# A change to a kernel

A Trainium2 kernel in Tile for eight cores. Each change is traced through the code before it is run; then its result is given, and at the end why.

## The inputs

From the reference program:

~~~python
D_MODEL = 1024
BATCH = 1
SEQ = 256
DEPTH = 2
MIX_A = 512
SGU_GROUPS = 4
SGU_DG = MIX_A // SGU_GROUPS
CHUNK = 128
N_Q_HEADS = 8
N_KV_HEADS = 2
HEAD_DIM = 64
GQ = N_Q_HEADS // N_KV_HEADS
MIX_B = N_Q_HEADS * HEAD_DIM
MIX_WIDTH = MIX_A + MIX_B
WINDOW = 128
BLOCK = 128
N_BUCKETS = 32
MAX_DISTANCE = 128
D_FF = 2816
IN_COLS = 2 * MIX_A + MIX_B + 2 * N_KV_HEADS * HEAD_DIM
EPS = 1e-6
NEG_INF = -1e30
kernel_name = "hybrid_sgu_swa_macaron_encoder"
_drawn_inputs = setup_float32
def setup_float32(seed: int = 0) -> dict:
    key = jax.random.key(0)
    ks = jax.random.split(key, 20)
    f = jnp.float32
    nrm = lambda k, shape, scale: jax.random.normal(k, shape, f) * scale
    gain = lambda k, shape: 1.0 + 0.05 * jax.random.normal(k, shape, f)
    return {
        "x": jax.random.normal(ks[0], (BATCH, SEQ, D_MODEL), f),
        "ffn1_norm": gain(ks[1], (DEPTH, D_MODEL)),
        "ffn1_w_in": nrm(ks[2], (DEPTH, D_MODEL, 2 * D_FF), D_MODEL ** -0.5),
        "ffn1_w_out": nrm(ks[3], (DEPTH, D_FF, D_MODEL), D_FF ** -0.5),
        "mix_norm": gain(ks[4], (DEPTH, D_MODEL)),
        "w_mix_in": nrm(ks[5], (DEPTH, D_MODEL, IN_COLS), D_MODEL ** -0.5),
        "sgu_norm": gain(ks[6], (DEPTH, MIX_A)),
        "sgu_w": nrm(ks[7], (DEPTH, SGU_GROUPS, CHUNK, CHUNK), 0.5 * CHUNK ** -0.5),
        "sgu_b": gain(ks[8], (DEPTH, SGU_GROUPS, CHUNK)),
        "q_norm": gain(ks[9], (DEPTH, HEAD_DIM)),
        "k_norm": gain(ks[10], (DEPTH, HEAD_DIM)),
        "sink": nrm(ks[11], (DEPTH, N_Q_HEADS), 0.5),
        "rel_bias": nrm(ks[12], (N_BUCKETS, N_Q_HEADS), 0.5),
        "w_mix_out": nrm(ks[13], (DEPTH, MIX_WIDTH, D_MODEL), MIX_WIDTH ** -0.5),
        "ffn2_norm": gain(ks[14], (DEPTH, D_MODEL)),
        "ffn2_w_in": nrm(ks[15], (DEPTH, D_MODEL, 2 * D_FF), D_MODEL ** -0.5),
        "ffn2_w_out": nrm(ks[16], (DEPTH, D_FF, D_MODEL), D_FF ** -0.5),
    }
def setup_float32(seed=0):
    import zlib
    import numpy as np
    out = dict(_drawn_inputs(seed))
    spreads = {}
    factors = {'sgu_norm': 3.929, 'q_norm': 8.0, 'k_norm': 8.0, 'sink': 8.0}
    for name, (base, spread) in spreads.items():
        noise = np.random.default_rng([zlib.crc32(name.encode()), seed]).standard_normal(out[name].shape)
        drawn = base * np.exp(spread * noise) if base else spread * noise
        out[name] = __import__('jax').numpy.asarray(drawn.astype(out[name].dtype))
    for name, factor in factors.items():
        out[name] = (out[name] * factor).astype(out[name].dtype)
    return out
def setup_inputs():
    return {k: jnp.asarray(v).astype(jnp.bfloat16) for k, v in setup_float32(0).items()}
~~~

## The kernel

This version passes the check below.

~~~python
import math
import ml_dtypes
import numpy as np
from concourse import mybir
import concourse.bass as bass
BF = mybir.dt.bfloat16
HF = mybir.dt.float16
F32 = mybir.dt.float32
A = mybir.AluOpType
AF = mybir.ActivationFunctionType
AX = mybir.AxisListType
ET = mybir.EngineType
G8 = [list(range(8))]
ALL = ("core_a", "core_b", "hbm")
D = 1024
EPS = 1e-6
GC = math.sqrt(2.0 / math.pi)
EHI = float(ml_dtypes.bfloat16(EPS / D))
ELO = float(ml_dtypes.bfloat16(EPS / D - EHI))
FF = ((1, 0), (2, 0), (1, 1), (2, 1))
def input_shard_spec():
    return {
        "ffn1_w_out": (None, ALL, None),
        "w_mix_out": (None, None, ALL),
        "mix_norm": (None, ALL),
        "ffn2_norm": (None, ALL),
        "sgu_norm": (None, ALL),
        "sgu_w": (None, ("core_a", "core_b"), None, None),
        "sgu_b": (None, ("core_a", "core_b"), None),
        "sink": (None, ALL),
        "rel_bias": (None, ALL),
    }
def _bucket(rel):
    nb, max_dist = 16, 128
    ret = (rel > 0).astype(np.int32) * nb
    n = np.abs(rel)
    me = nb // 2
    large = me + (np.log(np.maximum(n, 1).astype(np.float32) / me) / math.log(max_dist / me) * (nb - me)).astype(np.int32)
    large = np.minimum(large, nb - 1)
    return ret + np.where(n < me, n, large).astype(np.int32)
def _consts():
    c = np.zeros((33, 512), np.float32)
    t = np.arange(512) - 255
    b = _bucket(t)
    ok = np.abs(t) <= 128
    for i in range(512):
        c[b[i] if ok[i] else 32, i] = 1.0
    return c.astype(ml_dtypes.bfloat16)
def kernel(tc, ins, outs):
    nc = tc.nc
    PE, V, S, P = nc.tensor, nc.vector, nc.scalar, nc.gpsimd
    x, out = ins["x"], outs[0]
    const_d = nc.inline_tensor(_consts(), name="k_consts")
    vskew = nc.dram_tensor("vskew", [128, 512], BF, kind="Internal")
    with (
        tc.sbuf_pool(name="wp", bufs=1) as wp,
        tc.sbuf_pool(name="rp", bufs=1) as rp,
        tc.sbuf_pool(name="sb", bufs=1) as sb,
        tc.sbuf_pool(name="sb2", bufs=2) as sb2,
        tc.psum_pool(name="ps", bufs=1) as ps,
    ):
        pid = nc.sync.partition_id()
        ra = {s: [rp.tile([128, 8, 128], HF, name=f"ra{s}{h}") for h in range(2)] for s in (0, 2, 3)}
        rcs = {s: [rp.tile([64, 8, 128], HF, name=f"rcs{s}{h}") for h in range(2)] for s in (1, 4)}
        rca = {s: [rp.tile([64, 8, 128], HF, name=f"rca{s}{h}") for h in range(2)] for s in (1, 4)}
        rh = [[rp.tile([(128, 128, 96)[k], 8, 128], HF, name=f"rh{k}{h}") for h in range(2)] for k in range(3)]
        rg = [[rp.tile([128, 8, 128], HF if s < 5 else BF, name=f"rg{s}{h}") for h in range(2)] for s in range(6)]
        rs = [[rp.tile([8, 128], BF, name=f"rs{s}{h}") for h in range(2)] for s in range(5)]
        shared = [t[:] for grp in (*ra.values(), *rcs.values(), *rca.values(), *rh, *rg, *rs) for t in grp]
        cst = wp.tile([33, 512], BF, name="cst")
        ident = wp.tile([128, 128], BF, name="ident")
        identh = wp.tile([128, 128], HF, name="identh")
        idhalf = wp.tile([128, 128], HF, name="idhalf")
        identf = wp.tile([128, 128], F32, name="identf")
        ident2 = wp.tile([128, 128], F32, name="ident2")
        ones = wp.tile([128, 128], BF, name="ones")
        onesh = wp.tile([128, 64], HF, name="onesh")
        blk = wp.tile([128, 128], BF, name="blk")
        ehi = wp.tile([8, 128], BF, name="ehi")
        elo = wp.tile([8, 128], BF, name="elo")
        eps1 = wp.tile([128, 1], F32, name="eps1")
        eps2 = wp.tile([128, 1], F32, name="eps2")
        xa = [wp.tile([128, 1024], BF, name=f"xa{h}") for h in range(2)]
        xo = [wp.tile([128, 128], BF, name=f"xo{h}") for h in range(2)]
        grow = wp.tile([13, 128], BF, name="grow")
        gcol = wp.tile([128, 13], F32, name="gcol")
        wg, wu, wo = {}, {}, {}
        for f, l in FF:
            wg[f, l] = wp.tile([128, 8, 352], BF, name=f"wg{f}{l}")
            wu[f, l] = wp.tile([128, 8, 352], BF, name=f"wu{f}{l}")
            wo[f, l] = wp.tile([128, 3, 1024] if (f, l) != (2, 1) else [128, 3, 8, 128], BF, name=f"wo{f}{l}")
        wm = [wp.tile([128, 8, 384], BF, name=f"wm{l}") for l in range(2)]
        wmo = [wp.tile([64, 2, 8, 128], BF, name=f"wmo{l}") for l in range(2)]
        wsn = wp.tile([128, 2, 128], BF, name="wsn")
        wsT = [wp.tile([128, 128], BF, name=f"wsT{l}") for l in range(2)]
        brow = wp.tile([1, 2, 128], BF, name="brow")
        gqr = wp.tile([2, 64], BF, name="gqr")
        gkr = wp.tile([2, 64], BF, name="gkr")
        gqk2 = wp.tile([2, 2, 64], F32, name="gqk2")
        gqkc = wp.tile([128, 2], F32, name="gqkc")
        gs = wp.tile([128, 2, 64], BF, name="gs")
        snk = wp.tile([128, 2], BF, name="snk")
        relc = wp.tile([33, 1], BF, name="relc")
        bias = [[wp.tile([128, 258], BF, name=f"bias{l}{h}") for h in range(2)] for l in range(2)]
        vb16 = wp.tile([128, 512], BF, name="vb16")
        wz = vb16
        zz = [wp.tile([128, 256], HF, name=f"zz{h}") for h in range(2)]
        mk = wp.tile([1, 1], F32, name="mk")
        wq = []
        def pbank(shape, dt, name, tag):
            n = 2048 // (4 if dt == F32 else 2)
            t = ps.tile([128, n], dt, name=name, tag=tag)
            v = t[0 : shape[0], 0 : math.prod(shape[1:])]
            return v if len(shape) == 2 else v.rearrange("p (a b) -> p a b", b=shape[2])
        def dep(a, b):
            tc.add_manual_dep(a.ins, b.ins.name, mybir.DependencyInfo(mybir.DependencyClass.Sync, mybir.DependencyReason.DATA), reason="pace")
        def release(us, inst=None):
            while wq and us >= wq[0][0] - 0.05:
                c, fn = wq.pop(0)
                us -= c
                i = fn()
                if inst is not None:
                    dep(i, inst)
        def ld_in(f, l):
            w = ins[f"ffn{f}_w_in"][l, :, :]
            def one(t, o, c):
                return 1.08, lambda: nc.sync.dma_start(out=t[f, l][:, 4 * c : 4 * c + 4, :], in_=w[512 * c : 512 * c + 512, bass.ds(pid * 352 + o, 352)].rearrange("(r p) c -> p r c", p=128))
            wq.extend([one(wg, 0, 0), one(wg, 0, 1), one(wu, 2816, 0), one(wu, 2816, 1)])
        def ld_out(f, l):
            w = ins[f"ffn{f}_w_out"][l, :, :]
            t = wo[f, l]
            for k in range(3):
                n = (128, 128, 96)[k]
                if (f, l) == (2, 1):
                    s = w[:, bass.ds(pid * 128, 128)].rearrange("(r q) d -> r q d", q=352)[:, 128 * k : 128 * k + n, :].rearrange("r p d -> p r d")
                    for c in range(2):
                        wq.append((0.73, lambda s=s, n=n, k=k, c=c: nc.sync.dma_start(out=t[0:n, k, 4 * c : 4 * c + 4, :], in_=s[:, 4 * c : 4 * c + 4, :])))
                else:
                    s = w[128 * k : 128 * k + n, :] if f == 1 else w[bass.ds(pid * 352 + 128 * k, n), :]
                    wq.append((0.75, lambda s=s, n=n, k=k: nc.sync.dma_start(out=t[0:n, k, :], in_=s)))
        def ld_mix(l):
            w = ins["w_mix_in"][l, :, :]
            offs = [1024 + 64 * pid, 1536 + 64 * (pid // 4), 64 * pid, 512 + 64 * pid, 576 + 64 * pid - 128 * (pid % 2), 1664 + 64 * (pid // 4)]
            def one(i, o):
                return 0.73, lambda: nc.sync.dma_start(out=wm[l][:, :, 64 * i : 64 * i + 64], in_=w[:, bass.ds(o, 64)].rearrange("(r p) c -> p r c", p=128))
            wq.extend(one(i, o) for i, o in enumerate(offs))
            v = ins["w_mix_out"][l, :, :]
            for i in range(2):
                wq.append((0.73, lambda i=i: nc.sync.dma_start(out=wmo[l][:, i, :, :], in_=v[512 * i : 512 * i + 512, :].rearrange("(r p) d -> p r d", p=64))))
        with tc.manual_schedule(engines={ET.PE, ET.DVE, ET.Activation, ET.Pool, ET.SP}):
            ld_in(1, 0)
            ld_out(1, 0)
            ld_mix(0)
            for f, l in ((2, 0), (1, 1)):
                ld_in(f, l)
                ld_out(f, l)
            ld_mix(1)
            ld_in(2, 1)
            ld_out(2, 1)
            S.dma_start(out=xa[0][:], in_=x[0, 0:128, :])
            S.dma_start(out=grow[0:8, :], in_=ins["ffn1_norm"][0, :].rearrange("(s p) -> s p", p=128))
            S.preload_act_table_set("natural_log_exp_and_others")
            release(1.08)
            nc.sync.dma_start(out=xa[1][:], in_=x[0, 128:256, :])
            release(3.3)
            release(2.3)
            for h in range(2):
                nc.sync.dma_start(out=xo[h][:], in_=x[0, 128 * h : 128 * h + 128, bass.ds(pid * 128, 128)])
            nc.sync.dma_start(out=grow[8:9, :], in_=ins["ffn1_norm"][1:2, bass.ds(pid * 128, 128)])
            nc.sync.dma_start(out=wsn[:], in_=ins["sgu_w"][:, 0, :, :].rearrange("l p q -> p l q"))
            P.memset(identf[:], 0.0)
            P.affine_select(out=identf[:], in_=identf[:], compare_op=A.not_equal, fill=1.0, base=0, pattern=[[-1, 128]], channel_multiplier=1)
            P.dma_start(out=cst[:], in_=const_d[:, :])
            P.dma_start(out=relc[0:32, :], in_=ins["rel_bias"][:, :])
            P.dma_start(out=grow[9:11, :], in_=ins["mix_norm"][:, :])
            P.dma_start(out=grow[11:13, :], in_=ins["ffn2_norm"][:, :])
            P.dma_start(out=gqr[:], in_=ins["q_norm"][:, :])
            P.dma_start(out=gkr[:], in_=ins["k_norm"][:, :])
            V.memset(wz[:], 0.0)
            V.memset(ones[:], 1.0)
            V.memset(onesh[:], 1.0)
            V.memset(eps1[:], EPS)
            V.memset(eps2[:], EPS * EPS)
            V.memset(relc[32:33, :], -1.0e30)
            V.tensor_copy(ident[:], identf[:])
            V.memset(blk[:], 0.0)
            V.memset(blk[0:64, 0:64], 1.0 / 64)
            V.memset(blk[64:128, 64:128], 1.0 / 64)
            V.memset(ehi[:], EHI)
            V.memset(elo[:], ELO)
            for h in range(2):
                V.memset(zz[h][:, 128:256], 0.0)
            V.tensor_copy(identh[:], identf[:])
            P.tensor_scalar(out=ident2[:], in0=identf[:], scalar1=2.0, scalar2=None, op0=A.mult)
            V.tensor_scalar(out=idhalf[:], in0=identf[:], scalar1=0.5, scalar2=None, op0=A.mult)
            with tc.collective(replica_groups=G8, shared_outs=shared, sems=len(shared)) as cc:
                sem_i = [0]
                def xchg(dst, src, **kw):
                    s = cc.sems[sem_i[0]]
                    sem_i[0] += 1
                    inc = cc.remote_dma_broadcast_einops(dst, src, remote_sem=s, **kw)
                    cc.wait_inc(s, inc, acquire=[dst])
                def a2a(dst, src):
                    xchg(dst[:], src[:], rearrange="R p S f -> S p R f")
                def mark():
                    return P.memset(mk[:], 0.0)
                def ag(dst, src, pat="R p f -> S p R f"):
                    xchg(dst[:], src[:], repeat=pat)
                xin, rows, ss0 = [None, None], [None, None], [None, None]
                xold, xg = [None, None], [None, None]
                xin0 = [wp.tile([128, 8, 128], HF, name=f"xin0{h}") for h in range(2)]
                def init_half(h):
                    pts = [pbank([128, 4, 128], BF, name=f"pt{h}{c}", tag=(("o0", "o1"), ("t", "u2"))[h][c]) for c in range(2)]
                    if h == 0:
                        pgc = pbank([128, 8], BF, name="pgc", tag="st")
                        PE.transpose(pgc[:], grow[0:8, :], ident[0:8, 0:8])
                        V.tensor_copy(gcol[:, 0:8], pgc[:])
                    for r in range(8):
                        PE.transpose(pts[r // 4][:, r % 4, :], xa[h][:, 128 * r : 128 * r + 128], ident[:])
                    sq = sb.tile([128, 1024], BF, name="sq0", tag=f"po{h}")
                    ss0[h] = sb.tile([128, 1], F32, name="ss0", tag=f"ss0{h}")
                    S.activation(sq[:], xa[h][:], AF.Square, accum_out=ss0[h][:])
                    for c in range(2):
                        V.tensor_tensor(out=xin0[h][:, 4 * c : 4 * c + 4, :], in0=pts[c][:], in1=gcol[:, 4 * c : 4 * c + 4].unsqueeze(2).to_broadcast([128, 4, 128]), op=A.mult)
                    xin[h] = xin0[h]
                pend = [[], []]
                def warm(tag, n, c=512):
                    t = pbank([128, 512], F32, name="warm", tag=tag)
                    for _ in range(n):
                        PE.matmul(t[:, 0:c], ident[:], wz[:, 0:c], start=True, stop=True)
                NEXT = {9: 11, 11: 8, 8: 10, 10: 12}
                def flush(h, n=9):
                    for _ in range(n):
                        if pend[h]:
                            pend[h].pop(0)()
                def bc_mm(h, o):
                    if rows[h] is None:
                        PE.matmul(o, ss0[h][:].to_broadcast([128, 128]), identf[:], start=True, stop=True)
                    else:
                        PE.matmul(o, ones[0:8, :], rows[h][:], start=True, stop=True)
                def rstd1(src, name, scale, eps):
                    t = sb.tile([128, src.shape[-1]], F32, name="ln" + name, tag="ln" + name)
                    S.activation(t[:], src, AF.Ln, scale=scale, bias=eps[:])
                    return t
                def rstd2(o, t):
                    S.activation(o, t[:], AF.Exp, scale=-0.5)
                def rstd(o, src, name, scale, eps):
                    rstd2(o, rstd1(src, name, scale, eps))
                def ffn_norm(h):
                    pbc = pbank([128, 128], F32, name="pbc", tag="st")
                    bc_mm(h, pbc[:])
                    ibc = sb2.tile([128, 128], HF, name="ibc", tag=f"ibc{h}")
                    rstd(ibc[:], pbc[:], "bc", 1.0 / D, eps1)
                    return ibc
                def ffn_in(h, f, l, mid=lambda n: None, ibc=None, send=None):
                    xi, g_w, u_w = xin[h], wg[f, l], wu[f, l]
                    cols = [(0, 128), (128, 256), (256, 352)]
                    pg = pbank([128, 2, 128], F32, name="pg", tag="g")
                    pg2 = pbank([96, 128], F32, name="pg2", tag="t")
                    pu0 = pbank([128, 128], F32, name="pu0", tag="u" if send else "o1")
                    pu1 = pbank([128, 128], F32, name="pu1", tag="red" if send else "u")
                    pu2 = pbank([96, 128], F32, name="pu2", tag="u2")
                    def mm(o, w, c, rr=range(8)):
                        for r in rr:
                            PE.matmul(o, w[:, r, c[0] : c[1]], xi[:, r, :], start=(r == 0), stop=(r == 7))
                    pgs = (pg[:, 0, :], pg[:, 1, :], pg2[:])
                    pus = (pu0[:], pu1[:], pu2[:])
                    mm(pg[:, 0, :], g_w, cols[0])
                    if late:
                        flush(1 - h, 1)
                        ibc = ffn_norm(h)
                        late.pop()
                        flush(1 - h, 2)
                    mm(pg[:, 1, :], g_w, cols[1], range(4))
                    if ibc is None:
                        ibc = ffn_norm(h)
                    mm(pg[:, 1, :], g_w, cols[1], range(4, 8))
                    mm(pg2[:], g_w, cols[2])
                    if len(pend[1 - h]) == 1:
                        flush(1 - h)
                    mm(pu0[:], u_w, cols[0])
                    mm(pu1[:], u_w, cols[1])
                    if len(pend[1 - h]) == 4:
                        flush(1 - h, 1)
                    mm(pu2[:], u_w, cols[2])
                    return chain(pgs, pus, ibc, mid, send)()
                def chain(pgs, pus, ibc, mid=None, send=None):
                    gg = sb2.tile([128, 3, 128], HF, name="gg", tag="gg")
                    ee = sb.tile([128, 3, 128], F32, name="ee", tag="ee")
                    sl = sb2.tile([128, 3, 128], HF, name="sl", tag="sl")
                    uu = sb.tile([128, 3, 128], HF, name="uu", tag="uu")
                    hh = sb2.tile([128, 3, 128], HF, name="hh", tag="hh")
                    rn = (128, 128, 96)
                    def at(t, i):
                        return t[0 : rn[i], i, :]
                    def e(i):
                        S.activation(at(ee, i), at(gg, i), AF.Exp, scale=-1.0)
                    def n(i):
                        S.activation(at(ee, i), at(ee, i), AF.Ln, bias=1.0)
                    def g(i):
                        S.activation(at(sl, i), at(ee, i), AF.Exp, scale=-1.0)
                    def u(i):
                        V.tensor_tensor(out=at(uu, i), in0=pus[i], in1=ibc[0 : rn[i], :], op=A.mult)
                    def w(i):
                        V.tensor_tensor(out=at(sl, i), in0=at(sl, i), in1=at(gg, i), op=A.mult)
                    def o(i):
                        V.tensor_tensor(out=at(hh, i), in0=at(sl, i), in1=at(uu, i), op=A.mult)
                        if send:
                            send(i, at(hh, i))
                    for i in range(3):
                        V.tensor_tensor(out=at(gg, i), in0=pgs[i], in1=ibc[0 : rn[i], :], op=A.mult)
                    for fn, i in ((e, 0), (e, 1), (n, 0), (n, 1), (g, 0), (g, 1), (e, 2), (n, 2), (g, 2)):
                        fn(i)
                    def second():
                        for fn, i in ((w, 0), (w, 1), (w, 2), (u, 0), (o, 0), (u, 1), (o, 1), (u, 2), (o, 2)) if mid is None else ((u, 0), (u, 1), (w, 0), (w, 1), (o, 0), (mid, 3), (o, 1), (u, 2), (w, 2), (mid, 2), (o, 2)):
                            fn(i)
                        return hh
                    return second
                def ffn_out(h, f, l, st, mid):
                    hh = hhs[h]
                    w = wo[f, l]
                    o0 = pbank([128, 4, 128], F32, name="o0", tag="o0")
                    o1 = pbank([128, 4, 128], F32, name="o1", tag="o1")
                    for k in range(3):
                        n = (128, 128, 96)[k]
                        for d in range(8):
                            if d == 4:
                                mid(k)
                            o = (o0, o1)[d // 4]
                            PE.matmul(o[:, d % 4, :], w[0:n, k, 128 * d : 128 * d + 128], hh[0:n, k, :], start=(k == 0 and d % 4 == 0), stop=(k == 2 and d % 4 == 3))
                    po = sb.tile([128, 8, 128], HF, name="po", tag=f"po{h}")
                    V.tensor_copy(po[:, 0:4, :], o0[:])
                    S.activation(po[:, 4:8, :], o1[:], AF.Copy)
                    a2a(ra[st][h], po)
                    release(2.0 if h and st in (0, 3) else 2.9, mark())
                def finish_half(h, st, red, gi):
                    xs = sb.tile([128, 128], HF, name="xs", tag=f"xs{h}")
                    V.scalar_tensor_tensor(out=xs[:], in0=red[:], scalar=gcol[:, gi : gi + 1], in1=xg[h][:], op0=A.mult, op1=A.add)
                    ag(rg[st][h], xs)
                    if (st, h) in ((2, 0), (2, 1), (3, 0)):
                        release(0.75, mark())
                def next_x(h, red):
                    xn = sb2.tile([128, 128], F32, name="xn", tag=f"xold{h}")
                    V.tensor_tensor(out=xn[:], in0=red[:], in1=xold[h][:], op=A.add)
                    sq = sb.tile([128, 128], BF, name="sq", tag=f"sq{h}")
                    S.activation(sq[:], xn[:], AF.Square)
                    xold[h] = xn
                    return sq
                def stats(h, st, sq, gi):
                    xn = xold[h]
                    prow = pbank([1, 128], F32, name="prow", tag="st")
                    PE.matmul(prow[:], ones[:, 0:1], sq[:], start=True, stop=True)
                    row = sb.tile([1, 128], BF, name="row", tag=f"row{h}")
                    S.activation(row[:], prow[:], AF.Copy)
                    ag(rs[st][h], row, "R p f -> S (R p) f")
                    if h == 1 and st in (0, 1, 3, 4):
                        release(4.8 if st in (0, 3) else 3.8, mark())
                    if h == 0 and st in (1, 4):
                        release(1.1, mark())
                    if gi != 12:
                        ng = NEXT[gi]
                        xg[h] = sb2.tile([128, 128], F32, name="xgn", tag=f"xg{h}")
                        P.tensor_scalar(out=xg[h][:], in0=xn[:], scalar1=gcol[:, ng : ng + 1], scalar2=None, op0=A.mult)
                    xin[h], rows[h] = rg[st][h], rs[st][h]
                def reduce_to_next(h, st, gi):
                    box = []
                    def part1():
                        red = pbank([128, 128], F32, name="red", tag="red")
                        for s in range(8):
                            PE.matmul(red[:], idhalf[:], ra[st][h][:, s, :], start=(s == 0), stop=(s == 7))
                        box.append(red)
                    return [part1, lambda: finish_half(h, st, box[0], gi), lambda: box.append(next_x(h, box[0])), lambda: stats(h, st, box[1], gi)]
                hhs = [None, None]
                late = []
                def do_first(f, l, st, gi):
                    cols = [(0, 128), (128, 256), (256, 352)]
                    bank, ibc, ch = {}, [None, None], [None, None]
                    for h in range(2):
                        for t in range(2):
                            bank[h, t] = None
                    def view(h, t):
                        return [bank[h, t][0 : c[1] - c[0], k, :] for k, c in enumerate(cols)]
                    def part(h, t, c):
                        w = (wg, wu)[t][f, l]
                        if c == 0:
                            bank[h, t] = pbank([128, 3, 128], F32, name=f"f{h}{t}", tag=("g", "u", "t")[2 * h + t])
                        v = view(h, t)
                        for k in (0, 2, 1):
                            for r in range(4 * c, 4 * c + 4):
                                PE.matmul(v[k], w[:, r, cols[k][0] : cols[k][1]], xin[h][:, r, :], start=(k == 0 and r == 0), stop=(k == 1 and r == 7))
                    def first(h):
                        ch[h] = chain(view(h, 0), view(h, 1), ibc[h])
                    part(0, 0, 0)
                    init_half(1)
                    ibc[0] = ffn_norm(0)
                    part(0, 0, 1)
                    part(1, 0, 0)
                    part(0, 1, 0)
                    first(0)
                    setup_res()
                    part(0, 1, 1)
                    hhs[0] = ch[0]()
                    part(1, 0, 1)
                    ibc[1] = ffn_norm(1)
                    pu = [pbank([c[1] - c[0], 128], F32, name="pu", tag=t) for c, t in zip(cols, ("g", "u", "u2"))]
                    ch[1] = chain(view(1, 0), [p[:] for p in pu], ibc[1])
                    ffn_out(0, f, l, st, lambda k: None)
                    for p, c in zip(pu, cols):
                        for r in range(8):
                            PE.matmul(p[:], wu[f, l][:, r, c[0] : c[1]], xin[1][:, r, :], start=(r == 0), stop=(r == 7))
                    pend[0] = reduce_to_next(0, st, gi)
                    hhs[1] = ch[1]()
                    rest_a()
                    rest_b()
                    ffn_out(1, f, l, st, lambda k: None)
                    setup_g()
                    pend[1] = reduce_to_next(1, st, gi)
                def do_ffn(f, l, st, gi):
                    for h in range(2):
                        flush(h)
                        hhs[h] = ffn_in(h, f, l, lambda n: flush(1 - h, 1) if len(pend[1 - h]) == n else None)
                        ffn_out(h, f, l, st, lambda k: flush(1 - h) if k == 2 else None)
                        pend[h] = reduce_to_next(h, st, gi)
                def do_last():
                    f, l, st = 2, 1, 5
                    w = wo[f, l]
                    fin = [None, None]
                    bcs = [None, None]
                    for h in range(2):
                        flush(h)
                        if bcs[h] is None:
                            bcs[h] = ffn_norm(h) if h else None
                        ffn_in(h, f, l, ibc=bcs[h], send=lambda i, t, h=h: xchg(rh[i][h][:], t, repeat="R p f -> S p R f"))
                        if h == 0:
                            bcs[1] = ffn_norm(1)
                        fin[h] = pbank([128, 128], F32, name="fin", tag=("o0", "o1")[h])
                        PE.matmul(fin[h][:], xold[h][:], ident2[:], start=True, stop=False)
                    for h in range(2):
                        red = fin[h]
                        for k in range(3):
                            for r in range(8):
                                PE.matmul(red[:], rh[k][h][:, r, :], w[0 : (128, 128, 96)[k], k, r, :], start=False, stop=(k == 2 and r == 7))
                        xs = sb.tile([128, 128], BF, name="xsf", tag=f"xsf{h}")
                        ev = V.tensor_scalar(out=xs[:], in0=red[:], scalar1=0.5, scalar2=None, op0=A.mult)
                        ag(rg[st][h], xs)
                    for h in range(2):
                        i = nc.sync.dma_start(out=out[0, 128 * h : 128 * h + 128, :], in_=rg[st][h][:].rearrange("p a b -> p (a b)"))
                        if h == 0:
                            dep(i, ev)
                def do_mix(l, st, gi):
                    pqk, pz, pzu, pss, sm, sqk, qkT, vbt, iv, ibc, pexp, den, psc, red = ([None] * 2 for _ in range(14))
                    tt, sg, yy, rv = ([None] * 2 for _ in range(4))
                    V_ = (128, slice(0, 128))
                    U_ = (64, slice(128, 256))
                    VU = (128, slice(0, 256))
                    def head_mm(h, i):
                        if i:
                            bc_mm(h, sm[h][:, 0:128])
                        else:
                            PE.matmul(sm[h][:, 128:129], rows[h][:], ones[0:8, 0:1], start=True, stop=True)
                    lns = [[None, None], [None, None]]
                    def head_ln(h, i):
                        c = (slice(128, 129), slice(0, 128))[i]
                        lns[h][i] = rstd1(sm[h][:, c], ("iv", "bc")[i] + str(h), 1.0 / D, eps1)
                    def head_ex(h, i):
                        if i:
                            ibc[h] = sb.tile([128, 128], HF, name="ibcm", tag=f"ibc{h}")
                            rstd2(ibc[h][:], lns[h][1])
                        else:
                            iv[h] = sb.tile([128, 1], F32, name="iv", tag=f"iv{h}")
                            rstd2(iv[h][:], lns[h][0])
                    def pqk_mm(h):
                        pqk[h] = pbank([128, 128], F32, name="pqk", tag=("g", "u")[h])
                        pz[h] = pbank([128, 192], F32, name="pz", tag=("u2", "t")[h])
                        pzu[h] = pbank([64, 128], F32, name="pzu", tag=("t", "u2")[h])
                        sm[h] = pbank([128, 132], F32, name="sm", tag=("o0", "o1")[h])
                        pss[h] = pbank([128, 128], F32, name="pss", tag=("o1", "o0")[h])
                        for r in range(8):
                            PE.matmul(pqk[h][:, 0:128], wm[l][:, r, 0:128], xin[h][:, r, :], start=(r == 0), stop=(r == 7))
                        sqk[h] = sb.tile([128, 128], BF, name="sqk", tag=f"sqk{h}")
                        S.activation(sqk[h][:], pqk[h][:, 0:128], AF.Square)
                    def pss_mm(h, i):
                        q = pss[h]
                        if i:
                            PE.matmul(q[:], blk[:], sqk[h][:], start=False, stop=True)
                        else:
                            PE.matmul(q[:], ehi[:], rows[h][:], start=True, stop=False)
                            PE.matmul(q[:], elo[:], rows[h][:], start=False, stop=False)
                    def pz_mm(h, c):
                        for r in range(4 * c, 4 * c + 4):
                            PE.matmul(pz[h][:, 0:192], xin[h][:, r, :], wm[l][:, r, 192:384], start=(r == 0), stop=(r == 7))
                    def pzu_mm(h, c):
                        for r in range(4 * c, 4 * c + 4):
                            PE.matmul(pzu[h][:], wm[l][:, r, 128:192], xin[h][:, r, :], start=(r == 0), stop=(r == 7))
                    rqk = [None, None]
                    nms = [None, None]
                    def nrm(h):
                        rqk[h] = sb.tile([128, 128], F32, name="rqk", tag=f"rqk{h}")
                        rstd(rqk[h][:], pss[h][:], f"qk{h}", 1.0, eps2)
                    def qk(h):
                        qkT[h] = sb.tile([64, 2, 128], HF, name="qkT", tag=f"qkT{h}")
                        V.scalar_tensor_tensor(out=qkT[h][:, 1, :], in0=pqk[h][64:128, 0:128], scalar=gqkc[64:128, l : l + 1], in1=rqk[h][64:128, :], op0=A.mult, op1=A.mult)
                        V.tensor_tensor(out=qkT[h][:, 0, :], in0=pqk[h][0:64, 0:128], in1=rqk[h][0:64, :], op=A.mult)
                    def zv(h):
                        V.tensor_scalar(out=zz[h][:, 0:128], in0=pz[h][:, 0:128], scalar1=iv[h][:], scalar2=None, op0=A.mult)
                        tt[h] = sb.tile([128, 256], F32, name="z2", tag=f"z2{h}")
                        sg[h] = sb.tile([128, 256], HF, name="sg", tag=f"sg{h}")
                        yy[h] = sb.tile([128, 256], HF, name="y", tag=f"y{h}")
                    def zu(h):
                        V.tensor_tensor(out=zz[h][0:64, 128:256], in0=pzu[h][:], in1=ibc[h][0:64, :], op=A.mult)
                    def vb(h):
                        vbt[h] = sb.tile([128, 64], HF, name="vbt", tag=f"vbt{h}")
                        S.activation(vbt[h][:], pz[h][:, 128:192], AF.Copy, scale=iv[h][:])
                    def z2(h, p):
                        n, c = p
                        S.activation(tt[h][0:n, c], zz[h][0:n, c], AF.Square, scale=math.sqrt(0.044715))
                    def z3(h, p, E=V):
                        n, c = p
                        E.scalar_tensor_tensor(out=tt[h][0:n, c], in0=tt[h][0:n, c], scalar=1.0, in1=zz[h][0:n, c], op0=A.add, op1=A.mult)
                    def e1(h, p):
                        n, c = p
                        S.activation(tt[h][0:n, c], tt[h][0:n, c], AF.Exp, scale=-2.0 * GC)
                    def e2(h, p):
                        n, c = p
                        S.activation(tt[h][0:n, c], tt[h][0:n, c], AF.Ln, bias=1.0)
                    def e3(h, p):
                        n, c = p
                        S.activation(sg[h][0:n, c], tt[h][0:n, c], AF.Exp, scale=-1.0)
                    def gl(h, p, E=V):
                        n, c = p
                        E.tensor_tensor(out=yy[h][0:n, c], in0=sg[h][0:n, c], in1=zz[h][0:n, c], op=A.mult)
                    ssvs, vns = [None] * 2, [None] * 2
                    def ssv(h):
                        y = yy[h]
                        ssvs[h] = sb.tile([128, 1], F32, name="ssv", tag=f"ssv{h}")
                        junk = sb.tile([128, 128], BF, name="junk", tag="junk")
                        V.scalar_tensor_tensor(out=junk[:], in0=y[:, 0:128], scalar=1.0, in1=y[:, 0:128], op0=A.mult, op1=A.mult, accum_out=ssvs[h][:])
                    def rvs(h):
                        rv[h] = sb.tile([128, 1], F32, name="rv", tag=f"rv{h}")
                        rstd2(rv[h][:], rstd1(ssvs[h][:], f"rv{h}", 1.0 / 128, eps1))
                    def vn(h):
                        vns[h] = sb.tile([128, 64], HF, name="vn", tag=f"vn{h}")
                        V.scalar_tensor_tensor(out=vns[h][:], in0=yy[h][:, 0:64], scalar=rv[h][:], in1=gs[:, l, :], op0=A.mult, op1=A.mult)
                    psgs = [None] * 2
                    def gate_b(h):
                        psg = psgs[h] = pbank([64, 128], F32, name="psg", tag="st")
                        PE.matmul(psg[:], ones[0:1, 0:64], brow[:, l, :], start=True, stop=False)
                    def gate_w(h):
                        PE.matmul(psgs[h][:], vns[h][:], wsT[l][:], start=False, stop=True)
                    def gate2(h):
                        cs = sb.tile([64, 128], HF, name="cs", tag=f"cs{h}")
                        V.tensor_tensor(out=cs[:], in0=psgs[h][:], in1=yy[h][0:64, 128:256], op=A.mult)
                        ag(rcs[st][h], cs)
                    def att_b(h):
                        psc[h] = pbank([128, 257], F32, name="psc", tag=("red", "g")[h])
                        PE.matmul(psc[h][:], ident[:], bias[l][h][:, 0:257], start=True, stop=False)
                    def scores(h, bs):
                        for b in bs:
                            PE.matmul(psc[h][:, 128 * b : 128 * b + 128], qkT[h][:, 0, :], qkT[b][:, 1, :], start=False, stop=(b == 1))
                    def att_m(h):
                        nm = nms[h] = sb.tile([128, 1], F32, name="nm", tag=f"nm{h}")
                        V.tensor_reduce(out=nm[:], in_=psc[h][:], axis=AX.X, op=A.min)
                    def att_e(h):
                        nm = nms[h]
                        pexp[h] = sb.tile([128, 257], HF, name="pexp", tag=f"pexp{h}")
                        den[h] = sb.tile([128, 1], F32, name="den", tag=f"den{h}")
                        S.activation(pexp[h][:], psc[h][:], AF.Exp, bias=nm[:], scale=-1.0, accum_out=den[h][:])
                    rdens = [None, None]
                    rb, pdg, ppT, pT, pao = [None] * 2, [None] * 2, [None] * 2, [None] * 2, [None] * 2
                    def att_x(h):
                        ppT[h] = pbank([128, 2, 128], HF, name="ppT", tag=("t", "u")[h])
                        for b in range(2):
                            PE.transpose(ppT[h][:, b, :], pexp[h][:, 128 * b : 128 * b + 128], identh[:])
                    def att_t(h):
                        pT[h] = sb.tile([128, 2, 128], HF, name="pT", tag=f"pT{h}")
                        V.tensor_copy(pT[h][:], ppT[h][:])
                    def att_r(h):
                        rden = rdens[h] = sb.tile([128, 1], F32, name="rden", tag=f"rden{h}")
                        V.reciprocal(rden[:], den[h][:])
                    def att_d(h):
                        rden = rdens[h]
                        pdg[h] = sb.tile([128, 128], HF, name="pdg", tag=f"pdg{h}")
                        V.tensor_scalar(out=pdg[h][:], in0=identh[:], scalar1=rden[:], scalar2=None, op0=A.mult)
                    def att_b2(h):
                        pr = pbank([64, 128], F32, name="pr", tag=("red", "g")[h])
                        PE.matmul(pr[:], onesh[:], pdg[h][:], start=True, stop=True)
                        rb[h] = sb.tile([64, 128], HF, name="rb", tag=f"rb{h}")
                        S.activation(rb[h][:], pr[:], AF.Copy)
                    def att_p(h):
                        pao[h] = pbank([64, 128], F32, name="pao", tag=("o0", "o1")[h])
                        for b in range(2):
                            PE.matmul(pao[h][:], vbt[b][:], pT[h][:, b, :], start=(b == 0), stop=(b == 1))
                    def att_o(h):
                        ca = sb.tile([64, 128], HF, name="ca", tag=f"ca{h}")
                        V.tensor_tensor(out=ca[:], in0=pao[h][:], in1=rb[h][:], op=A.mult)
                        ag(rca[st][h], ca)
                        if h:
                            release(0.75, mark())
                    def mout(h, i):
                        if red[h] is None:
                            red[h] = pbank([128, 128], F32, name="redm", tag=("red", "o1")[h])
                            first = True
                        else:
                            first = False
                        src = (rcs, rca)[i][st][h]
                        for r in range(8):
                            PE.matmul(red[h][:], wmo[l][:, i, r, :], src[:, r, :], start=(first and r == 0), stop=(not first and r == 7))
                    def tail(h):
                        box = []
                        return [lambda: finish_half(h, st, red[h], gi), lambda: box.append(next_x(h, red[h])), lambda: stats(h, st, box[0], gi)]
                    flush(0)
                    if not l:
                        rest_c()
                        warm("g", 3)
                        flush(1, 3)
                    pqk_mm(0)
                    pz_mm(0, 0)
                    head_mm(0, 0)
                    head_ln(0, 0)
                    pss_mm(0, 0)
                    pss_mm(0, 1)
                    nrm(0)
                    head_mm(0, 1)
                    pz_mm(0, 1)
                    head_ex(0, 0)
                    head_ln(0, 1)
                    head_ex(0, 1)
                    if l:
                        flush(1, 3)
                    qk(0)
                    zv(0)
                    pzu_mm(0, 0)
                    pzu_mm(0, 1)
                    flush(1)
                    zu(0)
                    vb(0)
                    z2(0, VU)
                    z3(0, VU)
                    e1(0, VU)
                    att_b(0)
                    att_b(1)
                    scores(0, [0])
                    warm("st", 1)
                    pqk_mm(1)
                    head_mm(1, 0)
                    head_ln(1, 0)
                    e2(0, VU)
                    pss_mm(1, 0)
                    warm("st", 1)
                    pss_mm(1, 1)
                    nrm(1)
                    head_mm(1, 1)
                    head_ex(1, 0)
                    e3(0, VU)
                    head_ln(1, 1)
                    head_ex(1, 1)
                    pz_mm(1, 0)
                    pz_mm(1, 1)
                    qk(1)
                    scores(0, [1])
                    scores(1, [0, 1])
                    pzu_mm(1, 0)
                    pzu_mm(1, 1)
                    gl(0, VU)
                    att_m(0)
                    vb(1)
                    att_e(0)
                    ssv(0)
                    zv(1)
                    z2(1, V_)
                    rvs(0)
                    att_m(1)
                    att_e(1)
                    gate_b(0)
                    warm("o0", 1)
                    att_x(0)
                    warm("o0", 1)
                    att_r(0)
                    att_d(0)
                    att_b2(0)
                    att_t(0)
                    vn(0)
                    z3(1, V_)
                    e1(1, V_)
                    att_p(0)
                    att_x(1)
                    gate_w(0)
                    warm("o1", 3)
                    att_o(0)
                    att_r(1)
                    zu(1)
                    gate2(0)
                    att_d(1)
                    att_t(1)
                    e2(1, V_)
                    e3(1, V_)
                    att_b2(1)
                    att_p(1)
                    gate_b(1)
                    gl(1, V_)
                    z2(1, U_)
                    ssv(1)
                    att_o(1)
                    rvs(1)
                    z3(1, U_)
                    e1(1, U_)
                    vn(1)
                    e2(1, U_)
                    e3(1, U_)
                    warm("u2", 2, 128)
                    mout(0, 1)
                    mout(0, 0)
                    pend[0] = tail(0)
                    flush(0, 2)
                    mout(1, 1)
                    gate_w(1)
                    gl(1, U_)
                    gate2(1)
                    warm("u2", 2)
                    flush(0)
                    warm("u2", 2)
                    pend[1] = [lambda: mout(1, 0)] + tail(1)
                    late.append(1)
                def setup_res():
                    pv = pbank([128, 512], F32, name="pv", tag="red")
                    PE.matmul(pv[:], relc[:].to_broadcast([33, 128]), cst[:], start=True, stop=True)
                    S.activation(vb16[:], pv[:], AF.Copy, scale=-1.0)
                def setup_g():
                    for i in range(2):
                        V.scalar_tensor_tensor(out=gqk2[:, i, :], in0=gqr[:], scalar=-0.125, in1=gkr[:], op0=A.mult, op1=A.mult)
                def rest_a():
                    px = pbank([128, 528], BF, name="px", tag="red")
                    PE.transpose(px[:, 512:525], grow[:], ident[0:13, 0:13])
                    for h in range(2):
                        PE.transpose(px[:, 128 * h : 128 * h + 128], xo[h][:], ident[:])
                    V.tensor_copy(gcol[:, 8:13], px[:, 520:525])
                    for h in range(2):
                        xold[h] = sb2.tile([128, 128], F32, name=f"xold{h}", tag=f"xold{h}")
                        V.tensor_copy(xold[h][:], px[:, 128 * h : 128 * h + 128])
                    P.dma_start(out=vskew[:, :], in_=vb16[:])
                def rest_b():
                    for h in range(2):
                        xg[h] = sb2.tile([128, 128], F32, name=f"xg{h}", tag=f"xg{h}")
                        P.tensor_scalar(out=xg[h][:], in0=xold[h][:], scalar1=gcol[:, 9:10], scalar2=None, op0=A.mult)
                    for l in range(2):
                        for h in range(2):
                            P.tensor_scalar(out=bias[l][h][:, 256:257], in0=snk[:, l : l + 1], scalar1=-1.0, scalar2=None, op0=A.mult)
                    for h in range(2):
                        nc.sync.dma_start(out=bias[0][h][:, 0:256], in_=bass.AP(vskew, 255 - 128 * h, [[511, 128], [1, 256]]))
                def rest_c():
                    px = pbank([128, 256], BF, name="px2", tag="u2")
                    for l in range(2):
                        PE.transpose(px[:, 128 * l : 128 * l + 128], wsn[:, l, :], ident[:])
                    pq = pbank([128, 2], F32, name="pq", tag="t")
                    PE.transpose(pq[:], gqk2[:].rearrange("l a b -> l (a b)"), identf[0:2, 0:2])
                    V.tensor_copy(gqkc[:], pq[:])
                    for l in range(2):
                        V.tensor_copy(wsT[l][:], px[:, 128 * l : 128 * l + 128])
                warm("red", 4)
                init_half(0)
                P.dma_start(out=brow[:], in_=ins["sgu_b"][:, 0, :].unsqueeze(0))
                P.dma_start(out=snk[:], in_=ins["sink"].rearrange("l o -> o l").partition_broadcast(128).rearrange("p o l -> p (o l)"))
                warm("red", 1)
                release(2.25)
                nc.sync.dma_start(out=gs[:], in_=ins["sgu_norm"][:, :].partition_broadcast(128))
                do_first(1, 0, 0, 9)
                do_mix(0, 1, 11)
                for h in range(2):
                    P.tensor_copy(bias[1][h][:, 0:256], bias[0][h][:, 0:256])
                do_ffn(2, 0, 2, 8)
                do_ffn(1, 1, 3, 10)
                do_mix(1, 4, 12)
                do_last()
~~~

## The check

Each version is built for the chip and then run in the instruction-level simulator with its race detector on. The run must end, and the outputs must be finite and agree with the reference within bounds. A version can fail by a data race, a semaphore race, a deadlock, NaN or inf, wrong values, a read of memory that it has not written, or a refusal by the build. The simulator fills memory that was never written with NaN and refuses most reads of bytes that still belong to an earlier tile. Tile gives a tile its slot at its first write; tiles of one tag take their slots in the order in which the code first writes them, while other ready work may be reordered; a deadlock over slots is found when the kernel is built.

## Change 1, to the kernel above

~~~diff
--- before.py
+++ after.py
@@ -284,7 +284,7 @@
                         flush(1 - h, 1)
                     mm(pu2[:], u_w, cols[2])
                     return chain(pgs, pus, ibc, mid, send)()
-                def chain(pgs, pus, ibc, mid=None, send=None):
+                def chain(pgs, pus, ibc, mid=None, send=None, hook=None):
                     gg = sb2.tile([128, 3, 128], HF, name="gg", tag="gg")
                     ee = sb.tile([128, 3, 128], F32, name="ee", tag="ee")
                     sl = sb2.tile([128, 3, 128], HF, name="sl", tag="sl")
@@ -311,12 +311,16 @@
                         V.tensor_tensor(out=at(gg, i), in0=pgs[i], in1=ibc[0 : rn[i], :], op=A.mult)
                     for fn, i in ((e, 0), (e, 1), (n, 0), (n, 1), (g, 0), (g, 1), (e, 2), (n, 2), (g, 2)):
                         fn(i)
+                        if hook and fn is e and i == 1:
+                            hook()
                     def second():
-                        for fn, i in ((w, 0), (w, 1), (w, 2), (u, 0), (o, 0), (u, 1), (o, 1), (u, 2), (o, 2)) if mid is None else ((u, 0), (u, 1), (w, 0), (w, 1), (o, 0), (mid, 3), (o, 1), (u, 2), (w, 2), (mid, 2), (o, 2)):
+                        for fn, i in ((w, 0), (w, 1), (u, 0), (w, 2), (o, 0), (u, 1), (o, 1), (u, 2), (o, 2)) if not hook else ((w, 0), (u, 0), (w, 1), (o, 0), (u, 1), (o, 1), (w, 2), (u, 2), (o, 2)) if mid is None else ((u, 0), (u, 1), (w, 0), (w, 1), (o, 0), (mid, 3), (o, 1), (u, 2), (w, 2), (mid, 2), (o, 2)):
                             fn(i)
                         return hh
                     return second
                 def ffn_out(h, f, l, st, mid):
+                    out_send(h, st, out_mm(h, f, l, mid))
+                def out_mm(h, f, l, mid):
                     hh = hhs[h]
                     w = wo[f, l]
                     o0 = pbank([128, 4, 128], F32, name="o0", tag="o0")
@@ -328,11 +332,14 @@
                                 mid(k)
                             o = (o0, o1)[d // 4]
                             PE.matmul(o[:, d % 4, :], w[0:n, k, 128 * d : 128 * d + 128], hh[0:n, k, :], start=(k == 0 and d % 4 == 0), stop=(k == 2 and d % 4 == 3))
-                    po = sb.tile([128, 8, 128], HF, name="po", tag=f"po{h}")
-                    V.tensor_copy(po[:, 0:4, :], o0[:])
-                    S.activation(po[:, 4:8, :], o1[:], AF.Copy)
+                    return o0, o1
+                def out_send(h, st, os, us=None, half=None):
+                    po = half or sb.tile([128, 8, 128], HF, name="po", tag=f"po{h}")
+                    V.tensor_copy(po[:, 0:4, :], os[0][:])
+                    if not half:
+                        S.activation(po[:, 4:8, :], os[1][:], AF.Copy)
                     a2a(ra[st][h], po)
-                    release(2.0 if h and st in (0, 3) else 2.9, mark())
+                    release(us or (2.0 if h and st == 3 else 2.9), mark())
                 def finish_half(h, st, red, gi):
                     xs = sb.tile([128, 128], HF, name="xs", tag=f"xs{h}")
                     V.scalar_tensor_tensor(out=xs[:], in0=red[:], scalar=gcol[:, gi : gi + 1], in1=xg[h][:], op0=A.mult, op1=A.add)
@@ -398,21 +405,23 @@
                     part(0, 1, 0)
                     first(0)
                     setup_res()
+                    ibc[1] = ffn_norm(1)
                     part(0, 1, 1)
                     hhs[0] = ch[0]()
                     part(1, 0, 1)
-                    ibc[1] = ffn_norm(1)
+                    os = out_mm(0, f, l, lambda k: None)
+                    po = sb.tile([128, 8, 128], HF, name="po", tag="po0")
                     pu = [pbank([c[1] - c[0], 128], F32, name="pu", tag=t) for c, t in zip(cols, ("g", "u", "u2"))]
-                    ch[1] = chain(view(1, 0), [p[:] for p in pu], ibc[1])
-                    ffn_out(0, f, l, st, lambda k: None)
+                    ch[1] = chain(view(1, 0), [p[:] for p in pu], ibc[1], hook=lambda: S.activation(po[:, 4:8, :], os[1][:], AF.Copy))
+                    out_send(0, st, os, 1.5, po)
+                    rest_a()
                     for p, c in zip(pu, cols):
                         for r in range(8):
                             PE.matmul(p[:], wu[f, l][:, r, c[0] : c[1]], xin[1][:, r, :], start=(r == 0), stop=(r == 7))
                     pend[0] = reduce_to_next(0, st, gi)
                     hhs[1] = ch[1]()
-                    rest_a()
                     rest_b()
-                    ffn_out(1, f, l, st, lambda k: None)
+                    out_send(1, st, out_mm(1, f, l, lambda k: None), 0.75)
                     setup_g()
                     pend[1] = reduce_to_next(1, st, gi)
                 def do_ffn(f, l, st, gi):
@@ -742,12 +751,12 @@
                     for h in range(2):
                         xg[h] = sb2.tile([128, 128], F32, name=f"xg{h}", tag=f"xg{h}")
                         P.tensor_scalar(out=xg[h][:], in0=xold[h][:], scalar1=gcol[:, 9:10], scalar2=None, op0=A.mult)
+                    for h in range(2):
+                        nc.sync.dma_start(out=bias[0][h][:, 0:256], in_=bass.AP(vskew, 255 - 128 * h, [[511, 128], [1, 256]]))
+                def rest_c():
                     for l in range(2):
                         for h in range(2):
-                            P.tensor_scalar(out=bias[l][h][:, 256:257], in0=snk[:, l : l + 1], scalar1=-1.0, scalar2=None, op0=A.mult)
-                    for h in range(2):
-                        nc.sync.dma_start(out=bias[0][h][:, 0:256], in_=bass.AP(vskew, 255 - 128 * h, [[511, 128], [1, 256]]))
-                def rest_c():
+                            V.tensor_scalar(out=bias[l][h][:, 256:257], in0=snk[:, l : l + 1], scalar1=-1.0, scalar2=None, op0=A.mult)
                     px = pbank([128, 256], BF, name="px2", tag="u2")
                     for l in range(2):
                         PE.transpose(px[:, 128 * l : 128 * l + 128], wsn[:, l, :], ident[:])
@@ -761,7 +770,7 @@
                 P.dma_start(out=brow[:], in_=ins["sgu_b"][:, 0, :].unsqueeze(0))
                 P.dma_start(out=snk[:], in_=ins["sink"].rearrange("l o -> o l").partition_broadcast(128).rearrange("p o l -> p (o l)"))
                 warm("red", 1)
-                release(2.25)
+                release(3.0)
                 nc.sync.dma_start(out=gs[:], in_=ins["sgu_norm"][:, :].partition_broadcast(128))
                 do_first(1, 0, 0, 9)
                 do_mix(0, 1, 11)
~~~

### Trace

1. The diff, hunk by hunk.
 - `chain` gains `hook`, called on the ScalarE sequence after `e(1)`.
 - The order tuple in `second()` becomes a two-level conditional. It covers sl, uu and hh, and the `mid` callbacks.
 - `ffn_out` splits into `out_mm` (PSUM tags o0, o1) and `out_send` (tag po{h}, `a2a`, `release`). `out_send` takes optional `us` and `half`.
 - `do_first`: `ffn_norm(1)` (tag st) moves up, `out_mm(0)` goes before chain 1, `rest_a` (tag red) moves up, and the releases become 1.5 and 0.75.
 - The sink columns `bias[l][h][:,256:257]` move from Pool in `rest_b` to VectorE in `rest_c`.
 - The start-up `release(2.25)` becomes `release(3.0)`.

2. Hook and banks in `do_first`. Could the early ScalarE copy of o1 form a cycle? ScalarE runs e(0), e(1), then the copy. The copy needs `out_mm(0)`, which needs hh of half 0. VectorE writes that in `hhs[0] = ch[0]()`, ahead of the gg products of half 1. TensorE puts `part(1, 0, 1)` before `out_mm(0)`, so those products have their input. `po` shares tag po0 with `sq0`, which nothing reads. `pu` takes g, u and u2: g was read by chain 0's gg, u by `u(i)` in `ch[0]()`, and u2 by `init_half(1)`. No cycle is found.

3. `ffn_norm(1)` earlier: `ss0[1]` is written in `init_half(1)`, called before it. Tag st was last read by `ffn_norm(0)`'s Ln, earlier on ScalarE. This closes.

4. `rest_a` earlier: px uses tag red after pv, whose reader is `S.activation(vb16[:], pv[:], ...)` in `setup_res`. The grow rows and xo were all requested by DMAs at the start. `vskew` is written from vb16 after `setup_res`, and its reads remain later, in `rest_b`. The red tile of `pend[0]` comes later still, in `do_mix`. This closes.

5. Sink columns: VectorE reads snk (bf16, SBUF) and writes one bf16 column. `rest_c` runs at the head of `do_mix(0)`, before `att_b`, which reads columns 0:257. The later Pool copy touches only 0:256. This closes.

6. The conditional. It parses as X `if not hook else` (Y `if mid is None else` Z). `do_ffn` reaches `chain(pgs, pus, ibc, mid, send)` with no hook, so X is taken. X holds no `mid`; only Z has `(mid, 3)` and `(mid, 2)`. Thus `do_ffn`'s callbacks are never called. What remains of `pend[1 - h]` runs from `lambda k: flush(1 - h) if k == 2 else None`, inside `out_mm` at `k == 2`, `d == 4`. In instruction order this is harmless for red, st and xold: finish_half, next_x and stats still follow part1, and the stats matmul waits only on earlier VectorE and ScalarE work. But `finish_half` also calls `release(0.75, mark())` at (2,0), (2,1) and (3,0), so weight loads may now be issued too late. Is any of them needed before that point?

7. Counting the queue. Items are 1-4 in(1,0) at 1.08; 5-7 out(1,0) at 0.75; 8-15 mix(0) at 0.73; 16-19 in(2,0); 20-22 out(2,0); 23-26 in(1,1); 27-29 out(1,1). An item is popped if the budget is at least its cost minus 0.05.
 - `release(1.08)`: item 1. `release(3.3)`: 2-4. `release(2.3)`: 5-7.
 - `release(3.0)`: 2.27, 1.54, 0.81, 0.08; items 8-11.
 - `do_first`, 1.5: items 12-13. Then 0.75: item 14. The six wm pieces, 8-13, are out.
 - `do_mix(0)`, stats(1,0), 4.8: item 15 leaves 4.07; 16-18 leave 0.83. wmo's second piece (15) precedes `mout(0, 1)`.
 - `att_o(1)`, 0.75: item 19 needs at least 1.03, so nothing.
 - stats(0,1), 1.1: item 19. in(2,0) is complete before `do_ffn(2, 0, ...)`.

8. Continuing through stage 2.
 - stats(1,1), in half 0's `ffn_in`, 3.8: items 20-22 leave 1.55; 23 leaves 0.47. wo[2,0] is complete before use.
 - `out_send(0, 2)`, 2.9: items 24, 25 leave 0.74.
 - Half 1, `flush(0)` at k == 2: finish_half(0,2) gets 0.75 against 1.03, so nothing. stats(0,2) has no release.
 - `out_send(1, 2)`, 2.9 (h is 1 but st is 2): item 26 leaves 1.82, 27 leaves 1.07, 28 leaves 0.32. Item 29 needs 0.70 and stays queued.

9. Stage 3, `do_ffn(1, 1, 3, 10)`, half 0. Item 29 is `out=t[0:n, k, :]` with k = 2, n = 96: `wo[1,1][0:96, 2, :]`. Before `out_mm`, `ffn_in` does only `flush(1 - h, 1)` on the four entries, which is part1 and releases nothing. The chain calls no `mid`. In `out_mm`, k = 0 and 1 read items 27 and 28, already issued. At k = 2, d = 0, 1, 2, 3 the matmul reads `w[0:n, k, 128 * d : 128 * d + 128]`, columns 0 to 511 of the missing slice. Only then, at d == 4, does `mid(k)` flush finish_half(1,2), whose 0.75 pops item 29.

10. Could another writer fill those bytes, or could the later DMA be moved ahead of the read? wo[1,1] is its own tile in wp, written only by `ld_out(1, 1)`. The DMA is traced after the four matmuls, so the dependency between them is write after read, and the DMA must follow. Its pacing edge also ties it to a mark issued after finish_half. So four matmuls read 96 partitions by 512 columns that nothing has written, on every schedule.

11. Cross-check against the version before. Its pops are 2.25: 8-10; 2.9: 11-14; 2.0: 15-16; 4.8: 17-21; 0.75: 22; 1.1: 23; 3.8: 24-26. The first 2.9 in stage 2 then gives 27-29. wo[1,1] was complete a whole half earlier, so the same count fits a passing kernel. The loss comes from the smaller `do_first` releases together with the dropped `mid`, which would have popped item 29 through `(mid, 3)` before the output matmuls.

12. Remaining place: `do_last` passes a default `mid` that does nothing, so X loses no callback there; its `send` calls still run in order 0, 1, 2. The number of `xchg` calls and semaphores is unchanged.

13. Ranking. The certain fault is the read of `wo[1,1][0:96, 2, 0:512]` before its only write. NaN from that memory would spread into o0 and the output, but it is a consequence of the read. No earlier deadlock, race or refusal was found. The forecast is a failure by reading memory never written.

Verdict before the run: it reads memory that it has not written, or goes out of bounds (chance of passing: 4 in 100).

### Result

The version read memory that it had not written, or went out of bounds.

~~~text
concourse.bass_interp.WorkerFailure: Worker process crashed during simulation: 1 (exit code 1), 2 (exit code 1), 3 (exit code 1), 4 (exit code 1), 5 (exit code 1), 6 (exit code 1), 7 (exit code 1), 8 (exit code 1)
Worker 1 raised RuntimeError: Attempt to read data for sbuf tensor wo11_180 (id: 75) accessed memory that's uninitialized
(The other workers' errors are in this exception's `raised`, and on stderr.)
~~~

## Trying a fix

Steps 6 to 9 found this: `wo11_180` is `wo[1,1]`, whose item 29 waits behind the lost `(mid, 3)`. A repair can route `mid` chains to Z. The same shortage hits item 47, `wo[2,1]`: stats(1,4) spends 3.8 on 42-46, leaving 0.15 against 0.68, so it gets 4.8.

~~~diff
--- before.py
+++ after.py
@@ -315,5 +315,5 @@
                             hook()
                     def second():
-                        for fn, i in ((w, 0), (w, 1), (u, 0), (w, 2), (o, 0), (u, 1), (o, 1), (u, 2), (o, 2)) if not hook else ((w, 0), (u, 0), (w, 1), (o, 0), (u, 1), (o, 1), (w, 2), (u, 2), (o, 2)) if mid is None else ((u, 0), (u, 1), (w, 0), (w, 1), (o, 0), (mid, 3), (o, 1), (u, 2), (w, 2), (mid, 2), (o, 2)):
+                        for fn, i in ((w, 0), (w, 1), (u, 0), (w, 2), (o, 0), (u, 1), (o, 1), (u, 2), (o, 2)) if not hook and mid is None else ((w, 0), (u, 0), (w, 1), (o, 0), (u, 1), (o, 1), (w, 2), (u, 2), (o, 2)) if mid is None else ((u, 0), (u, 1), (w, 0), (w, 1), (o, 0), (mid, 3), (o, 1), (u, 2), (w, 2), (mid, 2), (o, 2)):
                             fn(i)
                         return hh
@@ -362,5 +362,5 @@
                     ag(rs[st][h], row, "R p f -> S (R p) f")
                     if h == 1 and st in (0, 1, 3, 4):
-                        release(4.8 if st in (0, 3) else 3.8, mark())
+                        release(3.8 if st == 1 else 4.8, mark())
                     if h == 0 and st in (1, 4):
                         release(1.1, mark())
~~~

`(mid, 3)` again runs finish_half(1,2) inside `second()`, so its 0.75 pops item 29 before `out_mm`. Later pops are 30-33, 34, 35-36, 37-40, none, 41, then 42-47 with 4.8, before `do_last` reads `wo[2,1]`. The queue ends empty. The order in `second()` for `do_ffn` is the one that passed before. The remaining risk is a race in the new `do_first` order that the crash hid. Chance of passing: 90 in 100.

The patched version passed the check.

The pass confirms that both loads now come before their reads; neither hunk was run alone, and the patched version was not run on a chip. The patch cures both faults. It gives up the change's new order in `second()` for `do_ffn` and `do_last`, which take the old one again, and lets the last stats mark release one load more. Raising the 0.75 of `out_send(1, ...)` in `do_first` to 1.5 would, by the count, also load both in time (not run).

## Why change 1 failed

The check asks that a read have an earlier write; the queue pays out only what its releases afford. Before the change two things gave slack: the last start-up release and the two of `do_first` gave 2.25 + 2.9 + 2.0 = 7.15, against 3.0 + 1.5 + 0.75 = 5.25 after it, and `(mid, 3)` ran `finish_half` before the output matmuls.

The second fault follows the same rule. A budget left below an item's threshold is lost, so the shortage travels down the queue. In the version before, stats(1,4) had only item 47 left to pop; after the change it had six, 42 to 47. No later call releases anything, so the final item would never be loaded, and `do_last` would read `wo[2,1][0:96, 2, 4:8, :]` unwritten. The first read ended the run before this could show.

On a chip the matmuls would use whatever the SBUF held: the code puts the first load after its reads and never issues the second (not run).

The trace in hindsight. The forecast was right. Steps 8 to 10 decided it; the recount gives the same leftovers, 0.74 after item 25 and 0.32 after item 28. One slip, in step 10: "a mark issued after finish_half"; the `mark()` stands inside `finish_half`, after its `ag`, and the order is unchanged. Step 11 holds: in the kernel before, the first 2.9 of stage 2 pops 27-29, so the dropped `mid` alone would not have starved the load. The trace stopped its count at item 29; carried to the end of the queue, it would also have found item 47 never issued. The failing run leaves the closures of steps 2 to 5 to the patched version, which keeps those lines and passed.

To carry over. When a change moves, shrinks or drops calls that release queued weight loads, or rewrites a nested conditional that selects them, recount the queue item by item up to the first matmul that reads each tile, and go on to the last item.
